# A change to a kernel

A Trainium2 kernel in raw Bass. Each change is traced through the code before it is run; then its result is given, and at the end why.

## The inputs

From the reference program:

~~~python
D_MODEL = 1024
BATCH = 1
SEQ = 512
DEPTH = 1
GRID_W = 64
MLA_HEADS = 8
MLA_NOPE = 64
MLA_ROPE = 32
MLA_V = 64
MLA_QK = MLA_NOPE + MLA_ROPE
Q_LORA = 256
KV_LORA = 128
MLA_WIDTH = MLA_HEADS * MLA_V
ROPE_THETA = 10000.0
Q_BLOCK = 128
NA_HEADS = 8
NA_DH = 64
NA_WIDTH = NA_HEADS * NA_DH
NA_KR_MAX = 8
NA_KC = 16
MIX_WIDTH = MLA_WIDTH + NA_WIDTH
OFF_CQ = 0
OFF_CKV = OFF_CQ + Q_LORA
OFF_KPE = OFF_CKV + KV_LORA
OFF_NA = OFF_KPE + MLA_ROPE
IN_COLS = OFF_NA + 3 * NA_WIDTH
N_GROUPS = 4
EXPERTS_PER_GROUP = 4
N_EXPERTS = N_GROUPS * EXPERTS_PER_GROUP
TOP_K_IN_GROUP = 2
D_EXPERT = 256
EPS = 1e-6
kernel_name = 'hybrid_mla_natten_hiermoe_encoder'
_drawn_inputs = setup_inputs
def setup_inputs(seed: int = 0) -> dict:
    key = jax.random.key(seed)
    ks = jax.random.split(key, 24)
    L, D = DEPTH, D_MODEL
    f32 = jnp.float32
    def nrm(k, shape, scale):
        return jax.random.normal(k, shape, f32) * scale
    def gain(k, shape):
        return 1.0 + 0.05 * jax.random.normal(k, shape, f32)
    return {
        'x': jax.random.normal(ks[0], (BATCH, SEQ, D), f32),
        'g_mix_norm': gain(ks[1], (L, D)),
        'w_in': nrm(ks[2], (L, D, IN_COLS), D ** -0.5),
        'g_q_a': gain(ks[3], (L, Q_LORA)),
        'w_q_b': nrm(ks[4], (L, Q_LORA, MLA_HEADS * MLA_QK), Q_LORA ** -0.5),
        'g_kv_a': gain(ks[5], (L, KV_LORA)),
        'w_kv_b': nrm(ks[6], (L, KV_LORA, MLA_HEADS * (MLA_NOPE + MLA_V)), KV_LORA ** -0.5),
        'g_mla_q': gain(ks[7], (L, MLA_QK)),
        'g_mla_k': gain(ks[8], (L, MLA_QK)),
        'g_na_q': gain(ks[9], (L, NA_DH)),
        'g_na_k': gain(ks[10], (L, NA_DH)),
        'na_rpb': nrm(ks[11], (L, NA_HEADS, 2 * NA_KR_MAX - 1, 2 * NA_KC - 1), 0.1),
        'g_mla_out': gain(ks[12], (L, MLA_WIDTH)),
        'g_na_out': gain(ks[13], (L, NA_WIDTH)),
        'w_out': nrm(ks[14], (L, MIX_WIDTH, D), MIX_WIDTH ** -0.5),
        'g_ffn_norm': gain(ks[15], (L, D)),
        'w_router_group': nrm(ks[16], (L, D, N_GROUPS), D ** -0.5),
        'b_router_group': nrm(ks[17], (L, N_GROUPS), 0.01),
        'w_router_expert': nrm(ks[18], (L, D, N_EXPERTS), D ** -0.5),
        'b_router_expert': nrm(ks[19], (L, N_EXPERTS), 0.01),
        'w_gate': nrm(ks[20], (L, N_EXPERTS, D, D_EXPERT), D ** -0.5),
        'w_up': nrm(ks[21], (L, N_EXPERTS, D, D_EXPERT), D ** -0.5),
        'w_down': nrm(ks[22], (L, N_EXPERTS, D_EXPERT, D), D_EXPERT ** -0.5),
    }
def setup_inputs(seed=0):
    import zlib
    import numpy as np
    out = dict(_drawn_inputs(seed))
    spreads = {}
    factors = {'b_router_group': 16.044, 'b_router_expert': 8.0}
    for name, (base, spread) in spreads.items():
        noise = np.random.default_rng([zlib.crc32(name.encode()), seed]).standard_normal(out[name].shape)
        drawn = base * np.exp(spread * noise) if base else spread * noise
        out[name] = __import__('jax').numpy.asarray(drawn.astype(out[name].dtype))
    for name, factor in factors.items():
        out[name] = (out[name] * factor).astype(out[name].dtype)
    return out
~~~

## The kernel

This version passes the check below. Parts that the changes do not touch are left out, as marked.

~~~python
import math
import numpy as np
import concourse.bass as bass
from concourse import mybir
from contextlib import ExitStack
P = 128
SEQ, D_MODEL = 512, 1024
T = SEQ // P
KD = D_MODEL // P
GRID_W = 64
ROWS = SEQ // GRID_W
TCOLS = GRID_W // T
ROPE_BASE = 10000.0
H = 8
NOPE, ROPE, DV = 64, 32, 64
QK = NOPE + ROPE
Q_LORA, KV_LORA = 256, 128
LAT = Q_LORA + KV_LORA + ROPE
DH = 64
NAW = H * DH
IN_COLS = LAT + 3 * NAW
KR_MAX, KC = 8, 16
RPB_R, RPB_C = 2 * KR_MAX - 1, 2 * KC - 1
RPB_N = H * RPB_R * RPB_C
RPB_PAD = 8
RB_RUN = (ROWS - 1) * RPB_C + 2 * KC
HALF = P // 2
WIN = [(max(P * t - HALF, 0), min(P * t + P + HALF, SEQ)) for t in range(T)]
G, EPG = 4, 4
E = G * EPG
# ... lines 31 to 33 left out
C_MIX, C_LAT, C_OUT, C_FFN = 0, 8, 11, 19
C_QG, C_KG, C_NQ, C_NK = 27, 28, 29, 30
NCOL = 31
# ... lines 37 to 39 left out
CAP, BLK = 96, 32
# ... lines 41 to 44 left out
K_TRI, K_ONE, K_E, K_BASE, K_I = 0, P, 2 * P, 2 * P + E, 2 * P + 2 * E
# ... lines 46 to 49 left out
NK = K_MINE + ITEMS
# ... lines 51 to 53 left out
def build(nc, x, cols_d, rows_d, rope_d, rpb_d, consts_d, w_in_lat, w_in_k, w_in_q, w_in_v, w_qb, w_kvb, w_out, w_r,
# ... lines 55 to 59 left out
    AX = mybir.AxisListType
    ctx = ExitStack()
    with ctx:
        def sem(name):
            return ctx.enter_context(nc.semaphore(name))
# ... lines 65 to 67 left out
        def at(kb, *shape, parts=P):
            n = math.prod(shape)
            a = arena[0:parts, int(kb * KB):int(kb * KB) + n]
            if len(shape) == 2:
                return a.rearrange("p (a b) -> p a b", a=shape[0])
            if len(shape) == 3:
                return a.rearrange("p (a b c) -> p a b c", a=shape[0], b=shape[1])
            return a
# ... lines 76 to 83 left out
        w_v = at(64, KD, NAW)
# ... lines 85 to 95 left out
        naq = at(147, T, NAW)
        nak = at(155, T, NAW)
        nav = at(163, T, NAW)
        v_sb = at(171, T, H * DV)
        rb = at(187, H, 256)
        naqT = at(179, 4, SEQ)
        nakT = at(187, 4, SEQ)
        sq = [at(195, 768), at(198, 768)]
        sq_qk = [at(140, 768), at(143, 768)]
# ... lines 105 to 115 stand in the diff
        w_r_sb = at(88, KD, G + E)
        konst = at(89, NK)
        w_gu = [at(kb, KD, 2 * F) for kb in (16, 48, 120, 32, 64)]
        w_dn = [at(kb, 2, D_MODEL) for kb in (80, 171, 195, 179, 187)]
        xg = [at(154.9375 + 4.015625 * i, ROW) for i in range(3)]
        xT = [at(147, KD, P), at(167, KD, P)]
# ... lines 122 to 143 left out
        cols = sm(NCOL)
# ... lines 145 to 165 left out
        nmax = sm(2, H)
        ssum = sm(2, 2, H)
        rsum = sm(2, 2, H)
        ms_x1 = sm(T)
        rs_x1 = sm(T)
        ms_o = sm(2, T)
        rs_o = sm(2, T)
        bank = [ctx.enter_context(nc.psum_tensor(f"bank{i}", [P, 512], fp32)) for i in range(8)]
        TPB = [bank[0], bank[1]]
        MMB = bank[2:6]
        SB = [bank[2], bank[3]]
        RB = [bank[4], bank[4], bank[4], bank[2]]
        OB = [bank[4], bank[5]]
        KB_OF = [bank[4], bank[4], bank[4], bank[5]]
        GU = [bank[2], bank[3]]
        YR = [[bank[4], bank[5]], [bank[6], bank[7]]]
        YB = [bank[6], bank[7]]
        s_id, s_cols, s_rows, s_rope = sem("identity_in"), sem("cols_in"), sem("rows_in"), sem("rope_in")
        s_x = [sem(f"x_in{t}") for t in range(T)]
        s_win = [sem(f"w_in_in{g}") for g in range(4)]
        s_wlat = sem("w_lat_first_half_in")
        s_wqb, s_wkvb, s_rb = sem("w_qb_in"), sem("w_kvb_in"), sem("rpb_in")
        s_wo = [sem("w_out_latent_half_in"), sem("w_out_na_half_in")]
        s_wr, s_out = sem("w_router_in"), sem("out_stored")
        s_sqx, s_tp = sem("x_squared"), sem("transposed")
        s_tpe = [sem("bank0_read_by_dve"), sem("bank1_read_by_dve")]
        s_tpa = [sem("bank0_read_by_act"), sem("bank1_read_by_act")]
        s_mm, s_mme = sem("projected"), sem("projection_read")
        s_sqr, s_sqf = sem("squares_ready"), sem("squares_read")
        s_latn = sem("latent_normed")
        s_nan = sem("na_normed")
# ... lines 197 to 206 stand in the diff
        s_k, s_zeros, s_zero = sem("constants_in"), sem("zeros_ready"), sem("slots_zeroed")
        s_pick, s_exps, s_sel = sem("tops_ready"), sem("top_exps_ready"), sem("choice_ready")
        s_rank, s_cnt, s_slot = sem("ranks_ready"), sem("ranks_read"), sem("slots_ready")
        s_counted, s_countr = sem("experts_counted"), sem("expert_counts_read")
        s_most, s_extra, s_final = sem("most_ready"), sem("extra_experts_ready"), sem("final_slots_ready")
        s_disp, s_over = sem("rows_dispatched"), sem("overflow_dispatched")
        s_wgu = [sem(f"w_gate_up_in{r}") for r in range(RING)]
        s_wdn = [sem(f"w_down_in{r}") for r in range(RING)]
        s_xg = [sem(f"item_rows_in{r}") for r in range(3)]
        s_tt, s_te = sem("expert_transposed"), sem("expert_transposes_read")
        s_gu, s_sil, s_hid = sem("gate_up_ready"), sem("silu_ready"), sem("hidden_ready")
        s_dn, s_ya, s_yv = sem("down_ready"), sem("y_left_copied"), sem("y_right_copied")
        s_add = [sem(f"y{r}_added_to_out") for r in range(3)]
# ... lines 220 to 240 stand in the diff
            kind, t, h = order[p]
            if kind in ("nap", "p"):
                u = (MU if kind == "nap" else 0) + t * H + h
                return s_PT[u % 2], u // 2 + 1
            act = kind in BY_ACT
            same = [k[0] not in ("nap", "p") and (k[0] in BY_ACT) == act for k in order[p % 2:p + 1:2]]
            return (s_tpa if act else s_tpe)[p % 2], sum(same)
        roots = [("x", t) for t in range(T)] + [("lat", 0)] + [("qk", t) for t in range(T)] + [("nak", 0), ("naq", 0)]
# ... lines 249 to 255 left out
        NAV = product["nav", 0]
# ... lines 257 to 388 left out
        def _(pool):
            n = [0]
            def link(ins):
                n[0] += 1
                ins.then_inc(c_pool, 1)
                pool.wait_ge(c_pool, n[0])
# ... lines 395 to 439 left out
            for kind, off in ((0, HALF // ROWS), (1, 0), (2, 0)):
                nj = bm_n[kind] // ROWS
                v = bm[kind].rearrange("p h (c r) -> p h c r", r=ROWS)
                for lo, hi in ((0, min(nj, RPB_C - off)), (min(nj, RPB_C - off), nj)):
                    if lo < hi:
                        src = bass.AP(tensor=rb.tensor, offset=rb.offset + RB_RUN - 1 - off - lo,
                                      ap=[list(rb.ap[0]), [256, H], [-1, hi - lo], [-RPB_C, ROWS]])
                        link(nc.gpsimd.tensor_copy(v[:, :, lo:hi, :], src))
                a, b = ((0, nj), (0, nj), (0, 8))[kind]
                link(nc.gpsimd.affine_select(out=v[:, :, a:b, :], in_=v[:, :, a:b, :], compare_op=ALU.is_ge,
                                             fill=NEG, base=8 * (a + off) + 7,
                                             pattern=[[0, H], [8, b - a], [0, ROWS]], channel_multiplier=-1))
                a, b = ((16, 24), (0, nj), (0, nj))[kind]
                link(nc.gpsimd.affine_select(out=v[:, :, a:b, :], in_=v[:, :, a:b, :], compare_op=ALU.is_ge,
                                             fill=NEG, base=120 - 8 * (a + off),
# ... lines 455 to 461 stand in the diff
                inverse_root_of(ms_x1[:, t:t + 1], rs_x1[:, t:t + 1])
            def send(t, k, at_slot, rows, done):
                nc.gpsimd.indirect_dma_start(
                    out=x_dram,
                    out_offset=bass.IndirectOffsetOnAxis(ap=at_slot[:, t, k:k + 1], axis=0),
# ... lines 467 to 530 left out
        def _(act):
# ... lines 532 to 536 left out
            def link(ins):
                n[0] += 1
                ins.then_inc(c_act, 1)
                act.wait_ge(c_act, n[0])
# ... lines 541 to 544 left out
            def projection(name, t, dst, width):
                i = product[name, t]
                act.wait_ge(s_root, root["x", t] + 1)
                act.wait_ge(s_mm, i + 1)
                nc.scalar.activation(dst[:, t, :], product_bank(i)[:, 0:width], ACT.Copy,
                                     scale=rs_x[:, t:t + 1]).then_inc(s_mme, 1)
            def queries_keys(t):
# ... lines 552 to 557 left out
                for b in range(2):
                    act.wait_ge(s_mm, i + 3 + b)
                    src = product_bank(i + 2 + b)[:, :].rearrange("p (h c) -> p h c", h=4)
                    nc.scalar.copy(k_sb[:, t, 4 * b:4 * b + 4, 0:NOPE], src[:, :, 0:NOPE]).then_inc(s_mme, 1)
                    nc.scalar.copy(v_sb[:, t, :].rearrange("p (h c) -> p h c", h=H)[:, 4 * b:4 * b + 4, :],
                                   src[:, :, NOPE:]).then_inc(s_mme, 1)
            def qk_turned(t):
                for w, (dst, col) in enumerate(((kT, C_KG), (qT, C_QG))):
                    for b in range(2):
                        p = turn[("k", "q")[w], t, b]
                        act.wait_ge(s_tp, p + 1)
                        nc.scalar.activation(dst[:, 4 * b:4 * b + 4, t * P:(t + 1) * P],
                                             TPB[p % 2][0:QK, :].rearrange("p (a b) -> p a b", a=4), ACT.Copy,
                                             scale=cols[0:QK, col:col + 1]).then_inc(s_tpa[p % 2], 1)
            def na_turned(name, t):
                dst, col = (nakT, C_NK) if name == "nak" else (naqT, C_NQ)
                p = turn[name, t, 0]
                act.wait_ge(s_tp, p + 1)
# ... lines 576 to 585 stand in the diff
                                          accum_out=ms_x1[:, t:t + 1]))
                act.sem_inc(s_x1sq, 1)
            def h2_rows(t):
                act.wait_ge(s_root, root["x1", t] + 1)
                nc.scalar.activation(h2s[t][:, 0:D_MODEL], x_sb[:, t, :], ACT.Copy, scale=rs_x1[:, t:t + 1]).then_inc(s_h2s, 1)
            def top_exps(t):
                act.wait_ge(s_pick, t + 1)
                r = route[:, t, :]
                nc.scalar.activation(r[:, 68:72], r[:, 0:G], ACT.Exp, bias=r[:, 73:74],
                                     accum_out=r[:, 72:73])
                nc.scalar.activation(r[:, 74:75], r[:, 33:34], ACT.Exp, bias=r[:, 75:76]).then_inc(s_exps, 1)
# ... lines 597 to 603 left out
            for t in range(2, T):
                projection("nak", t, nak, NAW)
            qk_turned(0)
            projection("naq", 0, naq, NAW)
            qk_turned(1)
            projection("naq", 1, naq, NAW)
            projection("naq", 2, naq, NAW)
# ... lines 611 to 638 stand in the diff
                if n_ in (H, H + 1):
                    link(nc.scalar.memzero(Pb[n_ % 2][:, 0:HALF]))
# ... lines 641 to 656 stand in the diff
            x1_squares(T - 1)
            h2_rows(T - 1)
            top_exps(T - 1)
            nc.scalar.activation(junk[:, 0:1], junk[:, 0:1], ACT.Silu)
# ... lines 661 to 674 left out
            def left_y(g):
# ... lines 676 to 679 left out
                nc.scalar.activation(y_sb[g % 3][:, 0:512], YR[g % 2][0][:, :], ACT.Copy,
                                     scale=tag_sb[:, g, 0:1]).then_inc(s_ya, 1)
# ... lines 682 to 695 left out
        def _(dve):
            n = [0]
            def link(ins):
                n[0] += 1
                ins.then_inc(c_dve, 1)
                dve.wait_ge(c_dve, n[0])
# ... lines 702 to 705 left out
            def with_gain(dst, key, blocks, col):
                p = turn[key]
                dve.wait_ge(s_tp, p + 1)
                nc.vector.tensor_tensor(dst, TPB[p % 2][:, 0:blocks * P].rearrange("p (a b) -> p a b", a=blocks),
                                        cols[:, col:col + blocks].unsqueeze(2).to_broadcast([P, blocks, P]),
                                        ALU.mult).then_inc(s_tpe[p % 2], 1)
# ... lines 712 to 737 left out
            def na_means(w, t):
                i = 3 * T + w * T + t
                dve.wait_ge(s_sqr, i + 1)
                nc.vector.tensor_reduce(ms_na[:, w, t, :], sq_qk[i % 2][:, 0:NAW].rearrange("p (h d) -> p h d", h=H),
                                        AX.X, ALU.add).then_inc(s_sqf, 1)
                if t == T - 1:
                    dve.wait_ge(s_sqf, i + 1)
                    nc.vector.tensor_scalar(rs_na[:, w], ms_na[:, w], 1.0 / DH, EPS, ALU.mult, ALU.add).then_inc(s_var, 1)
            def na_norm(w, t):
                v = (nak, naq)[w][:, t, :].rearrange("p (h d) -> p h d", h=H)
                dve.wait_ge(s_root, root[("nak", "naq")[w], 0] + 1)
                nc.vector.tensor_tensor(v, v, rs_na[:, w, t, :].unsqueeze(2).to_broadcast([P, H, DH]),
                                        ALU.mult).then_inc(s_nan, 1)
# ... lines 751 to 763 left out
            def qk_norm(t):
# ... lines 765 to 772 left out
                nc.vector.tensor_copy(k_sb[:, t, :, NOPE:QK], kpr[:, t:t + 1, :].to_broadcast([P, H, ROPE]))
                nc.vector.tensor_tensor(k_sb[:, t, :, 0:NOPE], k_sb[:, t, :, 0:NOPE],
                                        rs_qk[:, t, 2, :].unsqueeze(2).to_broadcast([P, H, NOPE]), ALU.mult).then_inc(s_kn, 1)
            def probs_out(key, u, blocks):
                p = turn[key]
                dve.wait_ge(s_tp, p + 1)
                if u >= 2:
                    dve.wait_ge(s_pv[u % 2], u // 2)
# ... lines 781 to 802 stand in the diff
                kind, t, b = key
                half = 1 if kind == "b" else 0
                dve.wait_ge(s_root, root["o" + kind, t] + 1)
                dve.wait_ge(s_y, group[key] + 1)
                xh = x_sb[:, t, b * 512:(b + 1) * 512]
                nc.vector.scalar_tensor_tensor(xh, YB[b][:, :], rs_o[:, half, t:t + 1], xh,
                                               ALU.mult, ALU.add).then_inc(s_x1, 1)
            def logits_out(t):
                r = route[:, t, :]
                gp, _, gm, gi, em, ei = (r[:, 8 * i:8 * i + 8] for i in range(6))
                kept, gf, ef = r[:, 48:64], r[:, 76:77], r[:, 78:80]
# ... lines 814 to 836 left out
            def ranks_out(t):
# ... lines 838 to 843 left out
                for k in range(TOP):
                    link(nc.vector.tensor_tensor_reduce(out=route[:, t, 112:128], in0=chosen(t, k), in1=early, scale=1.0,
                                                        scalar=0.0, op0=ALU.mult, op1=ALU.add,
                                                        accum_out=slot_f[:, 0, t, k:k + 1]))
                nc.vector.tensor_copy(slots[0][:, t, :], slot_f[:, 0, t, :]).then_inc(s_slot, 1)
            def weights_out(t):
                r = route[:, t, :]
                dve.wait_ge(s_exps, t + 1)
                link(nc.vector.tensor_scalar(r[:, 76:77], r[:, 74:75], 1.0, None, ALU.add))
                link(nc.vector.tensor_tensor(r[:, 77:78], r[:, 76:77], r[:, 72:73], ALU.mult))
                link(nc.vector.reciprocal(h2s[t][:, R_W0:R_W0 + 1], r[:, 77:78]))
                nc.vector.tensor_tensor(h2s[t][:, R_W1:R_W1 + 1], h2s[t][:, R_W0:R_W0 + 1], r[:, 74:75], ALU.mult)
                nc.vector.tensor_copy(h2s[t][:, R_E0:R_E0 + 1], route[:, t, 78:79])
                nc.vector.tensor_copy(h2s[t][:, R_TOK:R_TOK + 1], konst[:, K_ROW + t:K_ROW + t + 1]).then_inc(s_wts, 1)
# ... lines 858 to 885 stand in the diff
                t, h = divmod(n, H)
                lo, hi = WIN[t]
                kind = 0 if t == 0 else 2 if t == T - 1 else 1
                dve.wait_ge(s_S, MU + n + 1)
                dve.wait_ge(s_ex, MU + n - 1)
                nc.vector.tensor_tensor_reduce(out=s_bias[n % 2][:, 0:hi - lo], in0=SB[n % 2][:, 0:hi - lo],
                                               in1=bm[kind][:, h, :], scale=-1.0, scalar=3.0e38,
                                               op0=ALU.add, op1=ALU.min,
# ... lines 894 to 908 stand in the diff
                    side_turn(key)
                if s in ROUTER_AT:
                    logits_out(ROUTER_AT[s])
# ... lines 912 to 920 stand in the diff
            ranks_out(2)
            add_projected(("b", T - 1, 1))
            side_turn(("h2", T - 1, 1))
            logits_out(T - 1)
# ... lines 925 to 1023 left out
        def _(pe):
            def transposes(key, blocks):
                p = turn[key]
                if p >= 2:
                    pe.wait_ge(*bank_read(p - 2))
                for b, s in enumerate(blocks):
                    last = nc.tensor.transpose(TPB[p % 2][0:s.shape[-1], b * P:(b + 1) * P], s, ident)
                last.then_inc(s_tp, 1)
            def four(buf, b):
                return [buf[:, (4 * b + j) * P:(4 * b + j + 1) * P] for j in range(4)]
# ... lines 1034 to 1041 left out
            def bank_free(i):
                if i >= NAV + 2:
                    pe.wait_ge(s_mme, mme_after(i - 2))
                elif 4 <= i < NAV:
                    pe.wait_ge(s_mme, mme_after(i - 4))
            def projection_chunk(name, t, k, w, width):
                i = product[name, t]
                last = nc.tensor.matmul(product_bank(i)[:, 0:width], hT[:, k, t * P:(t + 1) * P], w[:, k, :],
                                        start=(k == 0), stop=(k == KD - 1))
                if k == KD - 1:
                    last.then_inc(s_mm, 1)
            def projection(name, t, w, width, ready):
                pe.wait_ge(ready, 16)
                bank_free(product[name, t])
                for k in range(KD):
                    projection_chunk(name, t, k, w, width)
# ... lines 1058 to 1074 left out
            for t in range(T):
                pe.wait_ge(*bank_read(turn["lat", t, 0]))
                i = product["q0", t]
                for lo, hi, w in ((0, 512, "q"), (512, H * QK, "q"), (0, 512, "kv"), (512, H * (NOPE + DV), "kv")):
                    bank_free(i)
                    for k in ((0, 1) if w == "q" else (2,)):
                        rhs = wqb_sb[:, k, lo:hi] if w == "q" else wkvb_sb[:, lo:hi]
                        last = nc.tensor.matmul(product_bank(i)[:, 0:hi - lo], latT[:, k, t * P:(t + 1) * P], rhs,
# ... lines 1083 to 1101 left out
            def scores(u):
                t, h = divmod(u, H)
                if u >= 2:
                    pe.wait_ge(s_ex, u - 1)
                nc.tensor.matmul(SB[u % 2][:, :], qT[:, h, t * P:(t + 1) * P], kT[:, h, :],
                                 start=True, stop=True).then_inc(s_S, 1)
# ... lines 1108 to 1122 stand in the diff
                else:
                    pe.wait_ge(s_mx, MU + 2 * s)
                for n in (2 * s, 2 * s + 1):
                    t, h = divmod(n, H)
                    lo, hi = WIN[t]
# ... lines 1128 to 1157 stand in the diff
            def out_projection(key, part):
                kind, t, b = key
                half = 1 if kind == "b" else 0
# ... lines 1161 to 1173 stand in the diff
                if part == 1:
                    last.then_inc(s_y, 1)
            def router(t, halves=(0, 1)):
                for b in halves:
                    pe.wait_ge(*bank_read(turn["h2", t, b]))
# ... lines 1179 to 1184 stand in the diff
                        last = nc.tensor.matmul(RB[t][:, 0:G + E], h2T[t % 2][:, k, :], w_r_sb[:, k, :],
                                                start=(k == 0), stop=(k == KD - 1))
                if b == 1:
                    last.then_inc(s_lg, 1)
            def ranks(t):
                pe.wait_ge(s_k, 16)
                pe.wait_ge(s_sel, t + 1)
                for i in range(t + 1):
                    last = nc.tensor.matmul(KB_OF[t][:, 32:32 + E], konst[:, K_ONE:K_ONE + P] if i < t else konst[:, K_TRI:K_TRI + P],
                                            sels[:, i, 0:E], start=(i == 0), stop=(i == t))
                last.then_inc(s_rank, 1)
            pe.wait_ge(s_mme, mme_after(NAV - 1))
            for t in range(T):
                for name in ("k", "q"):
# ... lines 1199 to 1249 stand in the diff
            router(T - 1, (0,))
            side_turn(("h2", T - 1, 1))
            router(T - 1, (1,))
            pe.wait_ge(s_sel, T)
            nc.tensor.matmul(KB_OF[T - 1][:, 32:32 + E], konst[:, K_TRI:K_TRI + P], sels[:, T - 1, 0:E],
                             start=False, stop=True).then_inc(s_rank, 1)
            for t in range(T):
                last = nc.tensor.matmul(bank[3][:, 0:E], konst[:, K_ONE:K_ONE + P], sels[:, t, 0:E],
                                        start=(t == 0), stop=(t == T - 1))
            last.then_inc(s_counted, 1)
            for p in (len(order) - 2, len(order) - 1):
                pe.wait_ge(*bank_read(p))
            def x_turns(g):
                into = YR[1] if g == 1 else TPB
                pe.wait_ge(s_xg[g % 3], 16 * (g // 3 + 1))
                for b in range(2):
                    if g >= 2:
                        pe.wait_ge(s_te, turn_x(g - 1 if g > 2 else 0, b) + 1)
                    for i in range(4):
                        k = 4 * b + i
                        last = nc.tensor.transpose(into[b][:, i * P:(i + 1) * P], xg[g % 3][:, k * P:(k + 1) * P], ident)
# ... lines 1271 to 1332 left out
    cols = np.concatenate([
        by_feature(a["g_mix_norm"][0]), by_feature(a["g_q_a"][0]), by_feature(a["g_kv_a"][0]),
        by_feature(a["g_mla_out"][0]), by_feature(a["g_na_out"][0]), by_feature(a["g_ffn_norm"][0]),
        padded(a["g_mla_q"][0][:NOPE]), padded(a["g_mla_k"][0][:NOPE]),
        padded(a["g_na_q"][0], a["g_na_q"][0]), padded(a["g_na_k"][0], a["g_na_k"][0])], axis=1)
# ... lines 1338 to 1353 left out
    konst = np.concatenate([
        np.triu(np.ones((P, P), f32), 1), np.ones((P, P), f32), np.tile(p[:E], (P, 1)),
        np.tile(CAP * p[:E], (P, 1)), np.tile(p[:EXTRA], (P, 1)), np.tile(p[:E] // EPG, (P, 1)), p[:, None] + P * p[:T] - FAR,
        FAR + FAR * np.stack([p[:, None] >= cut, p[:, None] < cut], axis=2).reshape(P, 2 * ITEMS),
        np.full((P, 1), FAR), (P * p[:ITEMS] + p[:, None]) // CAP], axis=1).astype(f32)
# ... lines 1359 to 1380 left out
~~~

## The check

Each version is built for the chip and then run in the instruction-level simulator with its race detector on. The run must end, and the outputs must be finite and agree with the reference within bounds. A version can fail by a data race, a semaphore race, a deadlock, NaN or inf, wrong values, a read of memory that it has not written, or a refusal by the build. The simulator fills memory that was never written with NaN and refuses most reads of bytes that still belong to an earlier tile. The race detector takes semaphore waits and drains, with what follows from them, as order. Queue order serves between TensorE's matmuls and transposes, except in the row-tile case below; on another engine it does not order a compute instruction's write after an earlier compute instruction's read, whatever the distance. It also counts as data races, when nothing orders them, two engines on one PSUM bank and 32-partition quadrant, reads included; two matmuls from different row tiles of one tiling mode into one bank and quadrant; and two Pool instructions in which different Q7 cores both read or both write the same 16 partitions, the cores being counted from each operand's start partition. A wait on an engine's compute instruction covers its earlier compute instructions. Most reads of SBUF or PSUM bytes last written under another tensor's name are refused, padding included.

## Change 1, to the kernel above

~~~diff
--- before.py
+++ after.py
@@ -105,11 +105,10 @@
         Pb = [at(195, 512), at(197, 512)]
         PT = [at(199, 4, P), at(201, 4, P)]
         s_bias = [at(90.5, 256), at(91.5, 256)]
-        o_lat = at(110, T, NAW)
-        o_na = at(155, 2, NAW)
-        mixTA = [at(140, 4, P), at(142, 4, P)]
+        mixTA = [at(110, 4, P), at(112, 4, P), at(114, 4, P), at(140, 4, P)]
         mixTB = at(144, 4, P)
-        scrap = at(144, NAW)
+        osq = [at(116, 4, P), at(142, 4, P)]
+        osum = at(146, P)
         h2s = [at(92.875 + 4.015625 * t, ROW) for t in range(T)]
         h2T = [at(147, KD, P), at(114, KD, P)]
         junk = at(151, D_MODEL)
@@ -197,10 +196,11 @@
         s_qn, s_kn, s_qr = sem("q_normed"), sem("k_normed"), sem("q_rotated")
         s_bm, s_gc = sem("bias_ready"), sem("gains_scaled")
         s_S = sem("scores_ready")
-        s_mx, s_ex = sem("max_ready"), sem("probs_ready")
+        s_mx, s_ex = sem("max_ready"), sem("exps_ready")
+        s_rs, s_ps = sem("row_scale_ready"), sem("probs_ready")
         s_pv = [sem("even_pv_done"), sem("odd_pv_done")]
         s_PT = [sem("even_probsT_ready"), sem("odd_probsT_ready")]
-        s_oe, s_osq = sem("attn_out_read"), sem("attn_out_squared")
+        s_oe, s_osq, s_osum = sem("attn_out_read"), sem("attn_out_squared"), sem("attn_out_squares_summed")
         s_y, s_x1 = sem("out_projected"), sem("out_projection_added")
         s_x1sq, s_h2s, s_lg, s_lgr = sem("x1_squared"), sem("h2_ready"), sem("logits_ready"), sem("logits_read")
         s_var, s_root = sem("variance_ready"), sem("root_ready")
@@ -220,21 +220,22 @@
         s_wts, s_tag = sem("row_tags_ready"), sem("tile_tags_ready")
         c_act, c_dve, c_pool = sem("act_chain"), sem("dve_chain"), sem("pool_chain")
         MU = T * H
-        NA_TURN = {18 + t: ("nak", t, 0) for t in range(T)} | {23 + t: ("naq", t, 0) for t in range(T)}
-        NA_TURN[30] = ("mixa", 0, 0)
-        SIDE_TURNS = {1: [("mixa", 1, 0)], 3: [("mixa", 2, 0)], 5: [("mixb", 0, 0)], 7: [("mixa", 3, 0)],
-                      8: [("mixb", 1, 0)], 9: [("h2", 0, 0), ("h2", 0, 1)], 11: [("h2", 1, 0), ("h2", 1, 1)],
-                      12: [("mixb", 2, 0)], 15: [("h2", 2, 0), ("h2", 2, 1)]}
+        PAIRS = MU // 2
+        SIDE_A = {9: ("nak", 0, 0), 10: ("nak", 2, 0), 11: ("naq", 0, 0), 13: ("naq", 2, 0)}
+        SIDE_B = {4: ("ms", 0, 0), 8: ("ms", 0, 1), 9: ("nak", 1, 0), 10: ("nak", 3, 0), 11: ("naq", 1, 0),
+                  12: ("ms", 0, 2), 13: ("naq", 3, 0)}
+        SIDE_TURNS = {1: [("ms", 0, 3)], 4: [("ms", 1, 0)], 8: [("ms", 1, 1)], 9: [("h2", 0, 0), ("h2", 0, 1)],
+                      11: [("h2", 1, 0), ("h2", 1, 1)], 12: [("ms", 1, 2)], 15: [("h2", 2, 0), ("h2", 2, 1)]}
         order = [("x", t, b) for t in range(T) for b in range(2)]
         order += [("lat", t, 0) for t in range(T)]
         order += [(w, t, b) for t in range(T) for w in ("k", "q") for b in range(2)]
-        for u in range(MU):
-            order += [NA_TURN[u]] if u in NA_TURN else []
-            order += [("p", *divmod(u, H))]
-        for s in range(MU // 2):
+        for s in range(PAIRS):
+            order += [("p", *divmod(2 * s, H))] + ([SIDE_A[s]] if s in SIDE_A else [])
+            order += [("p", *divmod(2 * s + 1, H))] + ([SIDE_B[s]] if s in SIDE_B else [])
+        for s in range(PAIRS):
             order += [("nap", *divmod(2 * s, H)), ("nap", *divmod(2 * s + 1, H))]
             order += SIDE_TURNS.get(s, [])
-        order += [("mixb", T - 1, 0), ("h2", T - 1, 0), ("h2", T - 1, 1)]
+        order += [("ms", 1, T - 1), ("h2", T - 1, 0), ("h2", T - 1, 1)]
         turn = {key: n for n, key in enumerate(order)}
         BY_ACT = ("k", "q", "nak", "naq")
         def bank_read(p):
@@ -455,7 +456,7 @@
                                              pattern=[[0, H], [-8, b - a], [0, ROWS]], channel_multiplier=1))
             pool.sem_inc(s_bm, 1)
             def out_root(half, t):
-                pool.wait_ge(s_osq, half * T + t + 1)
+                pool.wait_ge(*bank_read(turn["ms", half, t]))
                 inverse_root_of(ms_o[:, half, t:t + 1], rs_o[:, half, t:t + 1])
             def x1_root(t):
                 pool.wait_ge(s_x1sq, t + 1)
@@ -576,10 +577,16 @@
                 nc.scalar.activation(dst[:, :, t * P:(t + 1) * P],
                                      TPB[p % 2][:, :].rearrange("p (a b) -> p a b", a=4), ACT.Copy,
                                      scale=cols[:, col:col + 1]).then_inc(s_tpa[p % 2], 1)
+            def scaled(u, probs):
+                t, h = divmod(u % MU, H)
+                act.wait_ge(s_rs, u + 1)
+                nc.scalar.activation(probs, probs, ACT.Copy,
+                                     scale=rsum[:, t % 2, u // MU, h:h + 1]).then_inc(s_ps, 1)
             def out_squares(half, t):
                 act.wait_ge(s_oe, half * T + t + 1)
-                nc.scalar.activation(junk[:, 0:NAW] if half else scrap, o_na[:, t % 2, :] if half else o_lat[:, t, :], ACT.Square,
-                                     scale=NAW ** -0.5, accum_out=ms_o[:, half, t:t + 1]).then_inc(s_osq, 1)
+                act.wait_ge(s_osum, half * T + t)
+                nc.scalar.activation(osq[half], OB[t % 2][:, :].rearrange("p (a b) -> p a b", a=4), ACT.Square,
+                                     scale=NAW ** -0.5).then_inc(s_osq, 1)
             def x1_squares(t):
                 act.wait_ge(s_x1, group["b", t, 1] + 1)
                 link(nc.scalar.activation(junk, x_sb[:, t, :], ACT.Square, scale=D_MODEL ** -0.5,
@@ -611,28 +618,35 @@
             qk_turned(2)
             projection("naq", 3, naq, NAW)
             qk_turned(3)
-            for u in range(MU):
+            def exps(u):
                 t, h = divmod(u, H)
                 act.wait_ge(s_mx, u + 1)
                 if u >= 2:
                     act.wait_ge(s_tp, turn[("p", *divmod(u - 2, H))] + 1)
                 nc.scalar.activation(Pb[u % 2], SB[u % 2][:, :], ACT.Exp, bias=nmax[:, u % 2, h:h + 1],
                                      accum_out=ssum[:, t % 2, 0, h:h + 1]).then_inc(s_ex, 1)
-                if h == 0 and t > 0:
-                    projection("nav", t - 1, nav, NAW)
-                if h == 2 and t > 0:
-                    out_squares(0, t - 1)
-                if u - 1 in NA_TURN and NA_TURN[u - 1][0] in BY_ACT:
-                    if u - 1 == 18:
-                        act.wait_ge(s_bm, 1)
-                    na_turned(*NA_TURN[u - 1][:2])
+            for e in range(PAIRS):
+                s = e - 1
+                if s % 4 == 0 and s > 0:
+                    out_squares(0, s // 4 - 1)
+                exps(2 * e)
+                if s == 9:
+                    act.wait_ge(s_bm, 1)
+                if s in SIDE_A:
+                    na_turned(*SIDE_A[s][:2])
+                exps(2 * e + 1)
+                for u in (2 * e, 2 * e + 1):
+                    scaled(u, Pb[u % 2])
+                if s in SIDE_B and SIDE_B[s][0] in BY_ACT:
+                    na_turned(*SIDE_B[s][:2])
+                if s % 4 == 0 and s > 0:
+                    projection("nav", s // 4 - 1, nav, NAW)
             projection("nav", T - 1, nav, NAW)
-            for n_ in range(MU):
+            def na_exps(n_):
                 t, h = divmod(n_, H)
-                u = MU + n_
                 lo, hi = WIN[t]
                 at0 = lo - P * max(t - 1, 0)
-                act.wait_ge(s_mx, u + 1)
+                act.wait_ge(s_mx, MU + n_ + 1)
                 act.wait_ge(s_tp, turn[("nap", *divmod(n_ - 2, H)) if n_ >= 2 else ("p", T - 1, H - 2 + n_)] + 1)
                 if n_ in (0, 1):
                     link(nc.scalar.memzero(Pb[n_][:, P:3 * P].rearrange("p (a b) -> p a b", a=2)[:, :, HALF:]))
@@ -641,16 +655,24 @@
                 nc.scalar.activation(Pb[n_ % 2][:, at0:at0 + hi - lo], s_bias[n_ % 2][:, 0:hi - lo], ACT.Exp,
                                      bias=nmax[:, n_ % 2, h:h + 1], scale=-1.0,
                                      accum_out=ssum[:, t % 2, 1, h:h + 1]).then_inc(s_ex, 1)
-                if n_ == 1:
-                    out_squares(0, T - 1)
-                if h == 2 and t > 0:
-                    out_squares(1, t - 1)
-                if n_ in (17, 23, 31):
-                    x1_squares((17, 23, 31).index(n_))
-                if n_ in (19, 25):
-                    h2_rows((19, 25).index(n_))
-                if n_ in (27, 31):
-                    top_exps((27, 31).index(n_))
+            def na_scaled(n_):
+                lo, hi = WIN[n_ // H]
+                at0 = lo - P * max(n_ // H - 1, 0)
+                scaled(MU + n_, Pb[n_ % 2][:, at0:at0 + hi - lo])
+            for e in range(PAIRS):
+                s = e - 1
+                if s % 4 == 0:
+                    out_squares(1 if s else 0, s // 4 - 1 if s else T - 1)
+                for n_ in (2 * e, 2 * e + 1):
+                    na_exps(n_)
+                for n_ in (2 * e, 2 * e + 1):
+                    na_scaled(n_)
+                if e in (8, 11, 15):
+                    x1_squares((8, 11, 15).index(e))
+                if e in (9, 12):
+                    h2_rows((9, 12).index(e))
+                if e in (13, 15):
+                    top_exps((13, 15).index(e))
             out_squares(1, T - 1)
             h2_rows(2)
             top_exps(2)
@@ -781,22 +803,28 @@
                 nc.vector.tensor_copy(PT[u % 2][:, 0:blocks, :],
                                       TPB[p % 2][:, 0:blocks * P].rearrange("p (a b) -> p a b", a=blocks))\
                     .then_inc(s_PT[u % 2], 1)
-            def attn_out(half, t):
-                units = MU * half + (t + 1) * H
-                dve.wait_ge(s_pv[1], units // 2)
-                dve.wait_ge(s_ex, units)
-                link(nc.vector.reciprocal(rsum[:, t % 2, half, :], ssum[:, t % 2, half, :]))
-                ob = OB[t % 2][:, :].rearrange("p (h d) -> p h d", h=H)
-                kept = o_na[:, t % 2, :] if half else o_lat[:, t, :]
-                nc.vector.tensor_tensor(kept.rearrange("p (h d) -> p h d", h=H), ob,
-                                        rsum[:, t % 2, half, :].unsqueeze(2).to_broadcast([P, H, DV]),
+            def row_scale(u):
+                t, h = divmod(u % MU, H)
+                dve.wait_ge(s_ex, u + 1)
+                nc.vector.reciprocal(rsum[:, t % 2, u // MU, h:h + 1],
+                                     ssum[:, t % 2, u // MU, h:h + 1]).then_inc(s_rs, 1)
+            def mix_out(half, t):
+                for parity in range(2):
+                    dve.wait_ge(s_pv[parity], (MU * half + (t + 1) * H) // 2)
+                col = C_OUT + 4 * half
+                nc.vector.tensor_tensor(mixTB if half else mixTA[t],
+                                        OB[t % 2][:, :].rearrange("p (a b) -> p a b", a=4),
+                                        cols[:, col:col + 4].unsqueeze(2).to_broadcast([P, 4, P]),
                                         ALU.mult).then_inc(s_oe, 1)
+            def squares_sum(half, t):
+                dve.wait_ge(s_osq, half * T + t + 1)
+                nc.vector.tensor_reduce(osum, osq[half].rearrange("p a b -> p b a"), AX.X, ALU.add).then_inc(s_osum, 1)
             def side_turn(key):
                 kind, t, b = key
-                if kind == "mixa":
-                    with_gain(mixTA[t % 2], key, 4, C_OUT)
-                if kind == "mixb":
-                    with_gain(mixTB, key, 4, C_OUT + 4)
+                if kind == "ms":
+                    p = turn[key]
+                    dve.wait_ge(s_tp, p + 1)
+                    nc.vector.tensor_copy(ms_o[:, t, b:b + 1], TPB[p % 2][:, 0:1]).then_inc(s_tpe[p % 2], 1)
                 if kind == "h2":
                     with_gain(h2T[t % 2][:, 4 * b:4 * b + 4, :], key, 4, C_FFN + 4 * b)
             def add_projected(key):
@@ -858,28 +886,39 @@
             for t in range(T):
                 qk_means(t)
                 qk_norm(t)
-            for u in range(MU + 1):
-                if u < MU:
-                    dve.wait_ge(s_S, u + 1)
-                    if u >= 2:
-                        dve.wait_ge(s_ex, u - 1)
-                    nc.vector.tensor_reduce(nmax[:, u % 2, u % H:u % H + 1], SB[u % 2][:, :], AX.X, ALU.max,
-                                            negate=True).then_inc(s_mx, 1)
-                if u > 0:
-                    tt, hh = divmod(u - 1, H)
-                    if hh == 0 and tt > 0:
-                        attn_out(0, tt - 1)
-                    probs_out(("p", tt, hh), u - 1, 4)
-                    if u in (2, 3, 6, 7):
-                        w = u // 6
-                        for t in ((0, 1) if u % 4 == 2 else (2, 3)):
-                            na_means(w, t)
-                    if u in (8, 9, 10, 11):
-                        na_norm(0, u - 8)
-                    if u in (13, 14, 15, 16):
-                        na_norm(1, u - 13)
-                    if u - 1 in NA_TURN and NA_TURN[u - 1][0] == "mixa":
-                        side_turn(NA_TURN[u - 1])
+            for t in range(T):
+                na_means(0, t)
+            def score_max(u):
+                dve.wait_ge(s_S, u + 1)
+                if u >= 2:
+                    dve.wait_ge(s_ex, u - 1)
+                nc.vector.tensor_reduce(nmax[:, u % 2, u % H:u % H + 1], SB[u % 2][:, :], AX.X, ALU.max,
+                                        negate=True).then_inc(s_mx, 1)
+            score_max(0)
+            score_max(1)
+            row_scale(0)
+            row_scale(1)
+            for s in range(PAIRS):
+                if s % 4 == 0 and s > 0:
+                    mix_out(0, s // 4 - 1)
+                for u in (2 * s, 2 * s + 1):
+                    if s + 1 < PAIRS:
+                        score_max(u + 2)
+                    if u % 2 and s + 1 < PAIRS:
+                        row_scale(u + 1)
+                    probs_out(("p", *divmod(u, H)), u, 4)
+                if s + 1 < PAIRS:
+                    row_scale(2 * s + 3)
+                if s % 4 == 0 and s > 0:
+                    squares_sum(0, s // 4 - 1)
+                if s in (1, 2):
+                    for t in (2 * s - 2, 2 * s - 1):
+                        na_means(1, t)
+                if s in (3, 4, 5, 6):
+                    for t in (0, 1) if s % 2 else (2, 3):
+                        na_norm((s - 3) // 2, t)
+                if s in SIDE_B and SIDE_B[s][0] not in BY_ACT:
+                    side_turn(SIDE_B[s])
             dve.wait_ge(s_k, 16)
             dve.wait_ge(s_bm, 1)
             def biased(n):
@@ -894,15 +933,22 @@
                                                accum_out=nmax[:, n % 2, h:h + 1]).then_inc(s_mx, 1)
             biased(0)
             biased(1)
-            attn_out(0, T - 1)
-            for s in range(MU // 2):
-                if s > 0 and s % 4 == 0:
-                    attn_out(1, s // 4 - 1)
+            row_scale(MU)
+            row_scale(MU + 1)
+            for s in range(PAIRS):
+                if s % 4 == 0:
+                    half, t = (1, s // 4 - 1) if s else (0, T - 1)
+                    mix_out(half, t)
                 if 2 * s + 2 < MU:
                     biased(2 * s + 2)
                     biased(2 * s + 3)
                 for n_ in (2 * s, 2 * s + 1):
                     probs_out(("nap", *divmod(n_, H)), MU + n_, 2 if n_ // H in (0, T - 1) else 3)
+                if s % 4 == 0:
+                    squares_sum(half, t)
+                if s + 1 < PAIRS:
+                    row_scale(MU + 2 * s + 2)
+                    row_scale(MU + 2 * s + 3)
                 if s in GROUP_AT:
                     add_projected(GROUP_AT[s])
                 for key in SIDE_TURNS.get(s, []):
@@ -912,9 +958,10 @@
                 if s in RANKS_AT:
                     weights_out(RANKS_AT[s])
                     ranks_out(RANKS_AT[s])
-            attn_out(1, T - 1)
-            side_turn(("mixb", T - 1, 0))
+            mix_out(1, T - 1)
+            squares_sum(1, T - 1)
             logits_out(2)
+            side_turn(("ms", 1, T - 1))
             add_projected(("b", T - 1, 0))
             side_turn(("h2", T - 1, 0))
             weights_out(2)
@@ -1108,15 +1155,24 @@
             def accumulator_free(q):
                 if q >= 2:
                     pe.wait_ge(s_oe, q - 1)
-            def values(u):
-                t, h = divmod(u, H)
-                if h == 0:
+                    pe.wait_ge(s_osq, q - 1)
+            def value_pair(key, s, v, first, blocks):
+                t, pair = divmod(s, H // 2)
+                for j in range(2):
+                    pe.wait_ge(s_PT[j], (0 if key == "p" else PAIRS) + s + 1)
+                for b in range(blocks):
+                    for j in range(2):
+                        h = 2 * pair + j
+                        last = nc.tensor.matmul(OB[t % 2][DV * j:DV * (j + 1), pair * P:(pair + 1) * P],
+                                                v[:, first + b, h * DV:(h + 1) * DV], PT[j][:, b, :],
+                                                start=(b == 0), stop=(b == blocks - 1))
+                        if b == blocks - 1:
+                            last.then_inc(s_pv[j], 1)
+            def values(s):
+                t, pair = divmod(s, H // 2)
+                if pair == 0:
                     accumulator_free(t)
-                pe.wait_ge(s_PT[u % 2], u // 2 + 1)
-                for k in range(T):
-                    last = nc.tensor.matmul(OB[t % 2][:, h * DV:(h + 1) * DV], PT[u % 2][:, k, :],
-                                            v_sb[:, k, h * DV:(h + 1) * DV], start=(k == 0), stop=(k == T - 1))
-                last.then_inc(s_pv[u % 2], 1)
+                value_pair("p", s, v_sb, 0, T)
             def na_pair(s):
                 if s == 0:
                     pe.wait_ge(s_ex, MU)
@@ -1128,30 +1184,26 @@
                     r = HALF * (h % 2)
                     nc.tensor.matmul(SB[n % 2][:, 0:hi - lo], naqT[r:r + DH, h // 2, t * P:(t + 1) * P],
                                      nakT[r:r + DH, h // 2, lo:hi], start=True, stop=True).then_inc(s_S, 1)
-            def na_values(n):
-                t, h = divmod(n, H)
-                if h == 0:
+            def na_values(s):
+                t, pair = divmod(s, H // 2)
+                if pair == 0:
                     accumulator_free(T + t)
                     if t == T - 2:
                         pe.wait_ge(s_mme, mme_after(NAV + T - 1))
-                pe.wait_ge(s_PT[n % 2], (MU + n) // 2 + 1)
-                kt0 = max(t - 1, 0)
-                nb = 2 if t in (0, T - 1) else 3
-                for b in range(nb):
-                    last = nc.tensor.matmul(OB[t % 2][:, h * DV:(h + 1) * DV], PT[n % 2][:, b, :],
-                                            nav[:, kt0 + b, h * DH:(h + 1) * DH],
-                                            start=(b == 0), stop=(b == nb - 1))
-                last.then_inc(s_pv[n % 2], 1)
+                value_pair("nap", s, nav, max(t - 1, 0), 2 if t in (0, T - 1) else 3)
             def side_turn(key):
                 kind, t, b = key
                 if kind in ("nak", "naq"):
                     w = ("nak", "naq").index(kind)
                     pe.wait_ge(s_nan, w * T + t + 1)
                     transposes(key, four((nak, naq)[w][:, t, :], 0))
-                if kind in ("mixa", "mixb"):
-                    half = ("mixa", "mixb").index(kind)
-                    pe.wait_ge(s_oe, half * T + t + 1)
-                    transposes(key, four(o_na[:, t % 2, :] if half else o_lat[:, t, :], 0))
+                if kind == "ms":
+                    p = turn[key]
+                    pe.wait_ge(*bank_read(p - 2))
+                    pe.wait_ge(s_k, 16)
+                    pe.wait_ge(s_osum, t * T + b + 1)
+                    nc.tensor.matmul(TPB[p % 2][:, 0:1], osum, konst[:, K_ONE:K_ONE + 1], start=True,
+                                     stop=True).then_inc(s_tp, 1)
                 if kind == "h2":
                     pe.wait_ge(s_x1, group["b", t, b] + 1)
                     transposes(key, four(x_sb[:, t, :], b))
@@ -1161,13 +1213,13 @@
                 g = group[key]
                 if part == 0:
                     pe.wait_ge(s_wo[half], 16)
-                    pe.wait_ge(*bank_read(turn["mix" + kind, t, 0]))
+                    pe.wait_ge(s_oe, half * T + t + 1)
                     before = [i for i in range(g) if groups[i][2] == b]
                     if before:
                         pe.wait_ge(s_x1, before[-1] + 1)
                     else:
                         pe.wait_ge(s_mme, mme_after(NAV + T - 1))
-                src = mixTB if half else mixTA[t % 2]
+                src = mixTB if half else mixTA[t]
                 for k in (2 * part, 2 * part + 1):
                     last = nc.tensor.matmul(YB[b][:, :], src[:, k, :], w_o[half][:, k, b * 512:(b + 1) * 512],
                                             start=(k == 0), stop=(k == 3))
@@ -1179,6 +1231,7 @@
                     if b == 0 and t == 0:
                         pe.wait_ge(s_wr, 16)
                         pe.wait_ge(s_oe, T + T - 1)
+                        pe.wait_ge(s_osq, T + T - 1)
                     elif b == 0 and t < T - 1:
                         pe.wait_ge(s_cnt, t)
                     for k in range(4 * b, 4 * b + 4):
@@ -1199,51 +1252,66 @@
                     for b in range(2):
                         pe.wait_ge(*bank_read(turn[name, t, b]))
             pe.wait_ge(s_win[3], 16)
+            def nav_chunks(s):
+                for u in (2 * s, 2 * s + 1):
+                    if u % KD == 0:
+                        bank_free(NAV + u // KD)
+                    projection_chunk("nav", u // KD, u % KD, w_v, NAW)
+            def probs_turn(u):
+                pe.wait_ge(s_ps, u + 1)
+                transposes(("p", *divmod(u, H)), [Pb[u % 2][:, k * P:(k + 1) * P] for k in range(T)])
             scores(0)
-            for u in range(MU):
-                if u + 1 < MU:
-                    scores(u + 1)
-                if u % KD == 0:
-                    bank_free(NAV + u // KD)
-                projection_chunk("nav", u // KD, u % KD, w_v, NAW)
-                if u in NA_TURN:
-                    side_turn(NA_TURN[u])
-                pe.wait_ge(s_ex, u + 1)
-                transposes(("p", *divmod(u, H)), [Pb[u % 2][:, k * P:(k + 1) * P] for k in range(T)])
-                if u > 0:
-                    values(u - 1)
-            for t in range(T):
-                for name in ("nak", "naq"):
-                    pe.wait_ge(*bank_read(turn[name, t, 0]))
-            na_pair(0)
-            values(MU - 1)
+            scores(1)
+            for s in range(PAIRS):
+                more = s + 1 < PAIRS
+                if more:
+                    scores(2 * s + 2)
+                else:
+                    nav_chunks(s)
+                probs_turn(2 * s)
+                if s in SIDE_A:
+                    side_turn(SIDE_A[s])
+                if more:
+                    scores(2 * s + 3)
+                probs_turn(2 * s + 1)
+                if more:
+                    nav_chunks(s)
+                if s in SIDE_B:
+                    side_turn(SIDE_B[s])
+                if not more:
+                    for t in range(T):
+                        for name in ("nak", "naq"):
+                            pe.wait_ge(*bank_read(turn[name, t, 0]))
+                    na_pair(0)
+                values(s)
             for s in range(MU // 2):
                 if s + 1 < MU // 2:
                     na_pair(s + 1)
                 if s in GROUP_AT:
                     out_projection(GROUP_AT[s], 0)
                 for n in (2 * s, 2 * s + 1):
-                    pe.wait_ge(s_ex, MU + n + 1)
+                    pe.wait_ge(s_ps, MU + n + 1)
                     blocks = 2 if n // H in (0, T - 1) else 3
                     transposes(("nap", *divmod(n, H)), [Pb[n % 2][:, b * P:(b + 1) * P] for b in range(blocks)])
                 if s in GROUP_AT:
                     out_projection(GROUP_AT[s], 1)
                 for key in SIDE_TURNS.get(s, []):
                     side_turn(key)
-                for n in (2 * s, 2 * s + 1):
-                    na_values(n)
+                na_values(s)
                 if s in ROUTER_AT:
                     router(ROUTER_AT[s])
                 if s in RANKS_AT:
                     ranks(RANKS_AT[s])
-            side_turn(("mixb", T - 1, 0))
             router(2)
-            for part in range(2):
-                out_projection(("b", T - 1, 0), part)
+            out_projection(("b", T - 1, 0), 0)
+            side_turn(("ms", 1, T - 1))
+            out_projection(("b", T - 1, 0), 1)
             out_projection(("b", T - 1, 1), 0)
             ranks(2)
             side_turn(("h2", T - 1, 0))
             out_projection(("b", T - 1, 1), 1)
+            pe.wait_ge(s_oe, 2 * T)
+            pe.wait_ge(s_osq, 2 * T)
             for i in range(T - 1):
                 nc.tensor.matmul(KB_OF[T - 1][:, 32:32 + E], konst[:, K_ONE:K_ONE + P], sels[:, i, 0:E],
                                  start=(i == 0), stop=False)
~~~

### Trace

1. Hunks in order.
- SBUF: `o_lat`, `o_na`, `scrap` go. `mixTA` becomes four tiles (110, 112, 114, 140 KiB); new `osq` (116, 142) and `osum` (146).
- New semaphores `s_rs`, `s_ps`, `s_osum`.
- `order` rebuilt per pair `s`; "ms" turns replace "mixa"/"mixb".
- Pool `out_root` waits on the bank read of the "ms" turn.
- ACT: `scaled` rescales `Pb` in place; `out_squares` reads PSUM `OB[t % 2]` into `osq`; both loops run per pair.
- DVE: `row_scale`, `mix_out` (reads `OB`), `squares_sum`, "ms" copy; `na_means(0, ·)` moves before the loop.
- PE: `value_pair` writes `OB` partitions 0:64 and 64:128; an "ms" matmul goes into `TPB`; extra `s_osq` waits; reordered loops and tail.

2. Two readers of `OB`: are they ordered? `mix_out` increments `s_oe`, and `out_squares` waits `s_oe >= half*T+t+1`. ACT therefore reads after DVE. `accumulator_free(q)` waits on both `s_oe` and `s_osq` at `q-1`, so q=2 waits 1, tile 0's reads of bank 4. Closed.

3. `value_pair` start flags. The Trainium skill, PSUM — Partial Sum Buffer, states that a first matmul clears the written-bits only on the quadrants it writes. j=0 writes quadrants 0-1 and j=1 writes 2-3, so the interleaved groups are independent. Both use K=128 rows from partition 0, so they are column tiles of one row tile. lhsT `v` [keys, 64] with rhs `PT[j][:, b, :]` [keys, queries] gives features × tokens; feature index is pair·128 + j·64 + d, matching `cols[C_OUT + pair]`. `s_pv[j]` gains one per pair, so `mix_out(0,0)` waiting 4 means s=0..3 are done.

4. Turn order, MLA phase. There are 28 turns before, so p0 is turn 28. s=4: p8=36, p9=37, ms00=38; parity flips, so p10=39. `probs_out` increments `s_PT[u % 2]` and `bank_read` returns `s_PT[u % 2], u // 2 + 1`, independent of bank parity. s=9 gives p18, nak0, p19, nak1, and PE issues them in that order. The nap tail (`ms(1,3)`, h2(3,0), h2(3,1)) agrees on PE and DVE.

5. Deadlock search, MLA.
- First trip: ACT `exps(0)`, `exps(1)`, `scaled(0)` need `row_scale(0)`, which DVE issues after `score_max(0,1)`.
- PE s: `scores(2s+2)` needs `s_ex >= 2s+1`; `probs_turn(2s)` needs `scaled(2s)`, which comes from ACT e=s. DVE `row_scale(2s+2)` needs `exps(2s+2)`, which needs PE turn 2s. PE turn 2s+1 needs only `probs_out(2s-1)` or similar.
- s=4: `mix_out(0,0)` needs `values(3)`; ACT e=5 `out_squares(0,0)`; DVE `squares_sum` comes later in s=4; PE ms00 follows, then `values(4)`.
- s=9: ACT e=10 runs `na_turned(nak0)` after `exps(20)`; PE's p19 needs `bank_read(p18)`, the DVE `probs_out(18)` after `score_max(20)`. nak1 needs p19's neighbour nak0 read by ACT, which is done.
- `nav_chunks(8)` waits `mme_after(NAV)`: `projection("nav",0)` comes at ACT e=5, earlier. At s=15, chunks 30-31 precede ACT's `projection("nav",3)`, which follows e=13's nav 2. No cycle.

6. `s_nan` order. s=3 norms (0,0),(0,1); s=4 (0,2),(0,3); s=5 (1,0),(1,1); s=6 (1,2),(1,3). The counts are w·T+t+1 as PE expects. `na_norm(1,·)` needs root naq, after `na_means(1,3)` at s=2. The producers of `s_sqr` for these are left out.

7. `Pb` reuse. `exps(u)` waits `s_tp` for turn u-2, which waited `s_ps >= u-1`. `scaled(u)` waits `s_rs`, which follows `s_ex >= u+1`. `rsum[t%2, half, h]` is rewritten 16 units later, after `s_ex` of a later ACT instruction, which covers the earlier `scaled`. `ssum` is rewritten by `exps(u+16)`, after `s_mx` of a DVE instruction later than `row_scale(u)`. Closed.

8. `osq` and `osum`. `out_squares` q waits `s_osum >= q`, so the previous reduce is done. `squares_sum` q+1 overwrites `osum`, which PE's "ms" q reads. DVE's `side_turn(ms q)` waits `s_tp` for that matmul and comes earlier in DVE order: ms(0,2) at s=12, ms(0,3) at NA s=1 before `squares_sum(1,0)` at s=4, and ms(1,2) at s=12 before the tail. The matmul sums partitions per token; with `NAW ** -0.5` squared this is the mean square. EPS handling in `inverse_root_of` is left out.

9. Old tenants of new addresses.
- `mixTA[3]` at 140 and `osq[1]` at 142-144 overlap `sq_qk` (140-146). The last reader is DVE `na_means(1,3)` at s=2. `mix_out(0,3)` comes after many DVE waits on PE/ACT work that follows later DVE increments. `osq[1]` is written after `s_oe >= 5`.
- 110-118 was `o_lat`'s range. Its first new write is `mix_out(0,0)`, at about the point `attn_out(0,0)` stood.
- `osum` at 146-146.5 fits below `naq` at 147; whether lines left out place a live tile there cannot be seen.
- `mixTA[2]` shares 114 with `h2T[1]` (114-118, also `osq[0]`). `h2T[1]` is first written at NA s=11, after a PE turn that waited `s_x1` for ("b",1,·), which follows the "a" products reading `mixTA[2]` only if `GROUP_AT` places ("a",2,·) earlier. `GROUP_AT` is left out. The old mixa 2 turn at s=3 and mixa 3 at s=7 sharing two slots indicate the a-groups are early. `osq[0]`'s last reader is DVE NA s=0.

10. `mixTB` write-after-read. `mix_out(1,t)` now writes at the start of s=4, 8, 12 and the tail, against old s=5, 8 (side), 12 (side). `mix_out(1,1)` at s=8 waits `s_pv` for `na_values(7)`, so PE reads of `mixTB` for t=0 issued up to s=7 are covered. The old mixb 1 copy at the end of DVE s=8 followed PE's s=8 `out_projection` parts, so a ("b",0,·) group at s=8 was possible before. ACT's `x1_squares(0)` at e=8 waits for `group["b",0,1]`, and ACT e=8 precedes all of e=9; it moved from n=17 (e=8), unchanged. If ("b",0,1) sat at PE s=8, DVE adds it in s=8 after `probs_out` 16, 17, which needs `scaled` of e=8 only: possible in principle. With mixb 0 at s=5, groups at s=6, 7 fit; for t=1, `x1_squares(1)` at e=11 and h2 at s=11 bound the groups to s≤11; t=2 runs by s=15. Only t=0 depends on the unseen table, and `x1_squares(2)` moved consistently.

11. NA deadlock: `row_scale(MU+2s+2)` needs `na_exps(2s+2)`, which needs PE turn 2s and `biased`, both earlier. ACT `x1_squares(1)` at e=11 needs `add_projected` at DVE s≤10 or 11; DVE s=11 needs no ACT e=12 work before `row_scale(24)`, which does: it needs `na_exps(24)` at e=12, behind `x1_squares(1)`. So ("b",1,1) must be added by s=10. With mixb 1 at s=8, groups at 9 and 10 fit; likewise ("b",0,1) by s=7, which agrees with step 10. At e=15, `top_exps(1)` needs `logits_out(1)` by s=14 or within s=15, which has no `row_scale`. `h2_rows(1)` at e=12 needs only Pool. `top_exps(0)` at e=13 needs `logits_out(0)` by s=12; `router(0)` waits `s_osq >= 7`, from ACT e=13's start, so it sits at s≥12. At s=12 DVE's `row_scale(26,27)` needs e=13 exps, issued before `top_exps(0)`; closed if `ROUTER_AT` has 12, which `s_oe >= 7` and the old n=27 suggest.

12. Weighing. No printed line shows a certain fault. The riskiest new access is ACT's PSUM read of `OB`, closed by `act.wait_ge(s_oe, ...)` and the added `s_osq` waits before bank 4/5 reuse in `router` and the tail. Remaining exposure lies in unseen tables and aliased addresses. The forecast is a pass.

Verdict before the run: it passes the check (chance of passing: 62 in 100).

### Result

The version passed the check.

## Why change 1 passed

A near version failed with a data race:

~~~text
PsumBankConflict: PSUM bank conflict (core 0): DVE READ(bank4) and the earlier Activation READ(bank4) both use PSUM bank 4, partitions 0-31, and nothing orders them: the earlier instruction is Activation instruction #81 and engine DVE is only synchronized with Activation instructions through #78.
Prior Instruction I-1264 : ACT Activation wait:S[attn_out_squares_summed]>=0 out=[dt.float32@arena_set+29696:[[52224, 128], [1, 512]]] in=[dt.float32@bank4_set:[[512, 128], [1, 512]], 0, 0.04419417382415922, 0] func=ActivationFunctionType.Square  update:S[attn_out_squared]++1
[cut]
~~~

From that version to this one:

~~~diff
--- before.py
+++ after.py
@@ -584,6 +584,5 @@
                                      scale=rsum[:, t % 2, u // MU, h:h + 1]).then_inc(s_ps, 1)
             def out_squares(half, t):
-                for parity in range(2):
-                    act.wait_ge(s_pv[parity], (MU * half + (t + 1) * H) // 2)
+                act.wait_ge(s_oe, half * T + t + 1)
                 act.wait_ge(s_osum, half * T + t)
                 nc.scalar.activation(osq[half], OB[t % 2][:, :].rearrange("p (a b) -> p a b", a=4), ACT.Square,
~~~

The exposed place is `OB[t % 2]`, which after this change has two readers on different engines: DVE in `mix_out` and ACT in `out_squares`. The rule is in the check and in the Trainium skill, PSUM — Partial Sum Buffer: two engines on one bank and quadrant must be ordered, read against read included.

The line that keeps it right is `act.wait_ge(s_oe, half * T + t + 1)`. `mix_out` increments `s_oe` on its own PSUM read, so ACT starts after DVE has finished.

The near version waited on `s_pv[parity]` there. That orders ACT after the matmuls, and `mix_out` waits on the same counts, so both readers were released together. I-1264 is `out_squares(0, 0)`: it waits `attn_out_squares_summed >= 0`, reads bank4 (`OB[0]`), scales by 512^-0.5 = 0.0442, and writes offset 29696, which is 116 × 256, `osq[0]`. The DVE reader is not printed; it is likely `mix_out(0, 0)`.

By that page, such an overlap on trn2 raises `PSUM_COLLISION` and can return wrong data (not run on a chip). Reuse of banks 4 and 5 by PE is covered by the `s_oe` and `s_osq` waits in `accumulator_free`, in `router(0)` and before the tail's matmuls into `KB_OF[T - 1]`.

The trace in hindsight. Step 2 decided it, and step 12 named the closing wait.

Step 5, "PE turn 2s+1 needs only `probs_out(2s-1)`", is false: `probs_turn(2s+1)` also waits `s_ps >= 2s+2`. Its first-trip line is false as written for `exps(0)` and `exps(1)`: they wait on `s_mx`, `row_scale(0)` waits for `exps(0)`, and only `scaled(0)` needs `row_scale(0)`.

Step 10, "needs `scaled` of e=8 only: possible in principle", is false: `row_scale(MU+18)` precedes `add_projected` at DVE s=8 and needs e=9, behind `x1_squares(0)`, so the bound is s=7. Its "s≤11" is s≤10. Step 11 corrected both.

Steps 6 and 8 to 11 rested on left-out lines (`s_sqr` producers, `inverse_root_of`, tiles near 146, `GROUP_AT`, `ROUTER_AT`); steps 9 to 11 inferred table entries. The pass settles these for the simulator only.

To carry over. When a change gives a PSUM accumulator a second reader on another engine, check that one reader waits on the other's completion semaphore, since both waiting on the matmul leaves them unordered. Check also that the next matmul into that bank waits for both readers.
